# A change to a kernel

A Trainium2 kernel in raw Bass. Each change is traced through the code before it is run; then its result is given, and at the end why.

## The inputs

From the reference program:

~~~python
D_MODEL = 1024
BATCH = 1
SEQ = 512
DEPTH = 1
DEC_BATCH = 8
DEC_SEQ = 16
PAST_LEN = 512
CHUNK = 64
Q_BLOCK = 128
A_HEADS = 4
A_DH = D_MODEL // 16
A_DV = 2 * A_DH
A_WIDTH = A_HEADS * A_DV
G_HEADS = 4
G_DK = D_MODEL // 16
G_DV = D_MODEL // 8
G_WIDTH = G_HEADS * G_DV
G_RANK = 16
G_TAU = 16.0
MIX_WIDTH = A_WIDTH + G_WIDTH
SPLIT_SIZES = (A_HEADS * 2 * A_DH, A_HEADS * 2 * A_DH, A_WIDTH, G_HEADS * G_DK, G_HEADS * G_DK, G_WIDTH, G_RANK, G_WIDTH)
IN_WIDTH = 3088
N_GROUPS = 4
EXPERTS_PER_GROUP = 8
N_EXPERTS = N_GROUPS * EXPERTS_PER_GROUP
TOP_K_INNER = 2
D_EXPERT = D_MODEL // 4
EPS = 1e-6
kernel_name = 'hymba_diffattn_gla_hmoe_stream_step'
_drawn_inputs = setup_inputs
def setup_inputs(seed: int = 0) -> dict:
    key = jax.random.key(seed)
    ks = jax.random.split(key, 26)
    f32 = jnp.float32
    def nrm(k, shape, scale):
        return jax.random.normal(k, shape, f32) * scale
    def gain(k, shape):
        return 1.0 + 0.02 * jax.random.normal(k, shape, f32)
    return {
        'x_prompt': nrm(ks[0], (BATCH, SEQ, D_MODEL), 1.0),
        'x_sample': nrm(ks[1], (DEC_BATCH, DEC_SEQ, D_MODEL), 1.0),
        'cache_k': nrm(ks[2], (DEPTH, DEC_BATCH, PAST_LEN, A_HEADS, 2, A_DH), 1.0),
        'cache_v': nrm(ks[3], (DEPTH, DEC_BATCH, PAST_LEN, A_HEADS, A_DV), 1.0),
        'state_gla': nrm(ks[4], (DEPTH, DEC_BATCH, G_HEADS, G_DK, G_DV), 1.0),
        'norm1_gain': gain(ks[5], (DEPTH, D_MODEL)),
        'w_in': nrm(ks[6], (DEPTH, D_MODEL, IN_WIDTH), D_MODEL ** -0.5),
        'a_q_gain': gain(ks[7], (DEPTH, A_DH)),
        'a_k_gain': gain(ks[8], (DEPTH, A_DH)),
        'lambda_q1': nrm(ks[9], (DEPTH, A_DH), 0.1),
        'lambda_k1': nrm(ks[10], (DEPTH, A_DH), 0.1),
        'lambda_q2': nrm(ks[11], (DEPTH, A_DH), 0.1),
        'lambda_k2': nrm(ks[12], (DEPTH, A_DH), 0.1),
        'a_out_gain': gain(ks[13], (DEPTH, A_DV)),
        'w_a2': nrm(ks[14], (DEPTH, G_RANK, G_HEADS * G_DK), G_RANK ** -0.5),
        'b_a': nrm(ks[15], (DEPTH, G_HEADS * G_DK), 0.1),
        'g_out_gain': gain(ks[16], (DEPTH, G_DV)),
        'w_out': nrm(ks[17], (DEPTH, MIX_WIDTH, D_MODEL), MIX_WIDTH ** -0.5),
        'norm2_gain': gain(ks[18], (DEPTH, D_MODEL)),
        'w_group': nrm(ks[19], (DEPTH, D_MODEL, N_GROUPS), D_MODEL ** -0.5),
        'b_group': nrm(ks[20], (DEPTH, N_GROUPS), 0.01),
        'w_erouter': nrm(ks[21], (DEPTH, D_MODEL, N_EXPERTS), D_MODEL ** -0.5),
        'b_erouter': nrm(ks[22], (DEPTH, N_EXPERTS), 0.01),
        'w_gate': nrm(ks[23], (DEPTH, N_EXPERTS, D_MODEL, D_EXPERT), D_MODEL ** -0.5),
        'w_up': nrm(ks[24], (DEPTH, N_EXPERTS, D_MODEL, D_EXPERT), D_MODEL ** -0.5),
        'w_down': nrm(ks[25], (DEPTH, N_EXPERTS, D_EXPERT, D_MODEL), D_EXPERT ** -0.5),
    }
def setup_inputs(seed=0):
    import zlib
    import numpy as np
    out = dict(_drawn_inputs(seed))
    spreads = {}
    factors = {'a_q_gain': 2.796,
     'a_k_gain': 2.78,
     'lambda_q1': 2.744,
     'lambda_k1': 6.165,
     'b_group': 4.62,
     'b_erouter': 5.695}
    for name, (base, spread) in spreads.items():
        noise = np.random.default_rng([zlib.crc32(name.encode()), seed]).standard_normal(out[name].shape)
        drawn = base * np.exp(spread * noise) if base else spread * noise
        out[name] = __import__('jax').numpy.asarray(drawn.astype(out[name].dtype))
    for name, factor in factors.items():
        out[name] = (out[name] * factor).astype(out[name].dtype)
    return out
~~~

## The kernel

This version passes the check below. Parts that the changes do not touch are left out, as marked.

~~~python
from contextlib import ExitStack
import concourse.bass as bass
from concourse import mybir
F32 = mybir.dt.float32
F32R = mybir.dt.float32r
I32 = mybir.dt.int32
U32 = mybir.dt.uint32
ALU = mybir.AluOpType
ACT = mybir.ActivationFunctionType
AX = mybir.AxisListType
P = 128
D = 1024
DC = D // P
NT = 5
NP = 4
CHUNK = 64
NB = 8
Q = 16
PAST = 512
H = 4
DH = 64
DV = 128
RANK = 16
EPS = 1e-6
LAM_INIT = 0.8 - 0.6 * 1.0
NG = 4
EPG = 8
NE = NG * EPG
FE = 256
CAP = 64
PAIRS = NE // 2
ROUNDS = NT * P // CAP
SLOTS = NE * CAP
GU_W = DC * 2 * FE
DN_W = 2 * D
EXP_W = GU_W + DN_W
CW = NT * 512
NEG = -1e30
C_G, C_GV, C_GR, C_K, C_Q, C_V = range(6)
def build(nc, x, cache_kt, cache_v, state, w_main, w_ga, w_a2b, w_out, cols, k_gain, lam, w_r, b_r,
          w_gu, w_dn, y_out, k_out, v_out, sp_out, ss_out, hn_dram, ye_dram):
    ctx = ExitStack()
    with ctx:
        def sb(name, shape, dt=F32):
            return ctx.enter_context(nc.sbuf_tensor(name, shape, dt))
        def sem(name):
            return ctx.enter_context(nc.semaphore(name))
        bank = [ctx.enter_context(nc.psum_tensor(f"bank{i}", [P, 512], F32)) for i in range(8)]
        X = sb("X", [P, NT, D])
        def overlay(name, words):
            with nc.sbuf_tensor(f"{name}_r", [P, words], F32R) as r:
                pass
            return r, sb(name, [P, words])
        Zpad_r, Zpad = overlay("Zpad", EXP_W - 2 * CW + 6 * CW)
        hbuf_r, hbuf = overlay("hbuf", DC * NT * P)
        W_r, W = overlay("W", 8192)
        G_r, G = overlay("G", 8192)
        R0_r, R0 = overlay("R0", EXP_W)
        Z0 = EXP_W - 2 * CW
        def z(c, i, a=0, b=512):
            o = Z0 + c * CW + i * 512
            return Zpad[:, o + a:o + b]
        def zall(c):
            return Zpad[:, Z0 + c * CW:Z0 + (c + 1) * CW]
        ident = sb("ident", [P, P])
        tri64 = sb("tri64", [P, P])
        tri16 = sb("tri16", [P, P])
        strict = sb("strict", [P, P])
        ones = sb("ones", [P, P])
        iota128 = sb("iota128", [P, P])
        iota_i = sb("iota_i", [P, P], I32)
        desc_i = sb("desc_i", [P, EPG], I32)
        desc = sb("desc", [P, EPG])
        thr = sb("thr", [P, ROUNDS - 1])
        tok_i = sb("tok_i", [P, NT], I32)
        tok = sb("tok", [P, NT])
        bmask = sb("bmask", [P, NB])
        C0 = sb("C0", [P, H * Q])
        C1 = sb("C1", [P, H * Q])
        Cm = sb("Cm", [P, H * Q])
        Cb = sb("Cb", [P, 2, P])
        mA = sb("mA", [P, P])
        mB = sb("mB", [P, CHUNK])
        epsc = sb("epsc", [P, 1])
        colt = sb("colt", [P, 2 * DC + 3])
        g1, g2 = colt[:, 0:DC], colt[:, DC:2 * DC]
        qg, ag, gg = colt[:, 16:17], colt[:, 17:18], colt[:, 18:19]
        ag8 = sb("ag8", [P, 1])
        kg = sb("kg", [P, DH])
        wr = sb("wr", [P, DC, NG + NE])
        br = sb("br", [P, NG + NE])
        ssx = sb("ssx", [P, NT])
        stdx = sb("stdx", [P, NT])
# ... lines 94 to 129 left out
        HW = DC // 2 * 512
# ... lines 131 to 151 left out
        AT = R0[:, 0:2560].rearrange("p (i h e t) -> p i h e t", i=NT, h=2, e=2)
        qz = R0[:, 2560:4608].rearrange("p (h b t) -> p h b t", h=2, b=NB)
        S = R0[:, 4864:5120].rearrange("p (h v) -> p h v", h=2)
        tmpS = [R0[:, 5120 + k * 512:5632 + k * 512].rearrange("p (b h v) -> p b h v", b=2, h=2) for k in range(2)]
        NER = 3
        E = [[G[:, (2 * k + m) * 512:(2 * k + m + 1) * 512] for m in range(2)] for k in range(NER)]
        PT = [G[:, 3072 + k * 640:3712 + k * 640] for k in range(2)]
        enew = G[:, 4352:5376].rearrange("p (b t) -> p b t", b=NB)
        qbd = G[:, 5376:6400].rearrange("p (b h m q) -> p b h m q", b=NB, h=H, m=2)
        NKV = 5
        Kc = [r.rearrange("p (h t) -> p h t", h=H) for r in
              (W[:, 0:2048], W[:, 4096:6144], R0[:, 0:2048], Zpad[:, 0:2048], R0[:, 4096:6144])]
        Vc = [r.rearrange("p (j n) -> p j n", j=4) for r in
              (W[:, 2048:4096], W[:, 6144:8192], R0[:, 2048:4096], Zpad[:, 2048:4096], Zpad[:, 4096:6144])]
        wo = W[:, :].rearrange("p (c n) -> p c n", c=DC)
        WO_ORDER = (0, 4, 2, 6)
        woL = W_r[:, :].rearrange("p (c n) -> p c n", c=DC)
        KR0 = Z0 + C_K * CW
        woH = {0: [(0, 3 * 512, Zpad_r[:, KR0:KR0 + 3 * 512]), (3 * 512, 512, G_r[:, 11 * 512:12 * 512])],
               4: [(0, 2 * D, R0_r[:, 4 * D:6 * D])], 2: [(0, 2 * D, R0_r[:, 0:2 * D])],
               6: [(0, 2 * D, R0_r[:, 2 * D:4 * D])]}
        def wo_high_of(c0, o):
            for a, n, place in woH[c0]:
                if a <= o < a + n:
                    return place[:, o - a:o - a + 512]
        mixH = G_r[:, 0:DC * NT * P].rearrange("p (c t) -> p c t", c=DC)
        mixL = hbuf_r[:, :].rearrange("p (c t) -> p c t", c=DC)
        hn = [G[:, 6144 + k * D:6144 + (k + 1) * D] for k in range(2)]
        GR0 = Z0 + C_GR * CW
        h2T = [Zpad[:, GR0 + k * D:GR0 + (k + 1) * D].rearrange("p (c t) -> p c t", c=DC) for k in range(2)]
        at = [GR0 + 2048]
        def tmp(n):
            at[0] += n
            assert at[0] <= GR0 + CW
            return Zpad[:, at[0] - n:at[0]]
        NL = NG + NE
        Lg = tmp(NT * NL).rearrange("p (i n) -> p i n", i=NT)
        at[0] = GR0
        gmax = tmp(NT)
        ge = tmp(NT * NG).rearrange("p (i g) -> p i g", i=NT)
        gs = tmp(NT)
        goh = tmp(NT * NG).rearrange("p (i g) -> p i g", i=NT)
        gm2 = tmp(NT)
        egs = tmp(NT * NE).rearrange("p (i g e) -> p i g e", i=NT, g=NG)
        esel = [tmp(NT * EPG).rearrange("p (i e) -> p i e", i=NT) for _ in range(2)]
        oh = [tmp(NT * EPG).rearrange("p (i e) -> p i e", i=NT) for _ in range(2)]
        mk = tmp(2 * NT).rearrange("p (k i) -> p k i", k=2)
        mk2 = tmp(NT)
        dm = tmp(NT)
        den = tmp(NT)
        M = tmp(2 * NT * NE).rearrange("p (k i g e) -> p k i g e", k=2, i=NT, g=NG)
        Ms = tmp((NT + 1) * NE)
        rk = tmp(2 * NT).rearrange("p (k i) -> p k i", k=2)
        pk = tmp(2 * NT).rearrange("p (k i) -> p k i", k=2)
        rn = tmp(2 * NT).rearrange("p (k i) -> p k i", k=2)
        loc = tmp(2 * NT).rearrange("p (k i) -> p k i", k=2)
        qk = tmp(2 * NT).rearrange("p (k i) -> p k i", k=2)
        cmpr = tmp(2 * NT * (ROUNDS - 1)).rearrange("p (m j) -> p m j", m=2 * NT)
        mprod = tmp(2 * NT * NE).rearrange("p (k n) -> p k n", k=2)
        Mp = tmp(4 * NT * PAIRS).rearrange("p (a k i n) -> p a k i n", a=2, k=2, i=NT)
        rmask = tmp(2 * NT).rearrange("p (k i) -> p k i", k=2)
        none = tmp(2 * (PAIRS + 1))
        cnt = tmp(1)
        ovf_f = tmp(1)
        assert at[0] <= GR0 + 2048
        OH0 = KR0
        Rt = hbuf[:, 0:4 * NT * (PAIRS + 1)].rearrange("p (k i a n) -> p k i a n", k=2, i=NT, a=2)
        OH = Zpad[:, OH0:OH0 + 1280].rearrange("p (n s) -> p n s", n=2 * NT)
        ebuf = [R0[:, :], Zpad[:, 0:EXP_W], Zpad[:, Z0 + 6 * CW - EXP_W:], G[:, 0:EXP_W]]
        egu = [e[:, 0:GU_W].rearrange("p (c n) -> p c n", c=DC) for e in ebuf]
        edn = [e[:, GU_W:EXP_W].rearrange("p (f n) -> p f n", f=2) for e in ebuf]
        gu4 = hbuf[:, D:D + GU_W].rearrange("p (c n) -> p c n", c=DC)
        dn4 = G[:, EXP_W:EXP_W + DN_W].rearrange("p (f n) -> p f n", f=2)
        NXS = 2
        xs = [W[:, k * D:(k + 1) * D] for k in range(NXS)]
        xsT = [W[:, (2 + k) * D:(3 + k) * D].rearrange("p (c s) -> p c s", c=DC) for k in range(2)]
        ysb = [W[:, (4 + k) * D:(5 + k) * D] for k in range(2)]
        sil = [W[:, (6 + k) * D:(6 + k) * D + FE] for k in range(2)]
        hs = [W[:, (6 + k) * D + 256:(6 + k) * D + 256 + FE] for k in range(2)]
        hTs = [W[:, (6 + k) * D + 512:(6 + k) * D + 768].rearrange("p (f s) -> p f s", f=2) for k in range(2)]
        NYG = 3
        yg = [R0[:, k * 2 * D:(k + 1) * 2 * D] for k in range(NYG)]
        ld_x = [sem(f"ld_x{i}") for i in range(NT)]
        ld_cols = sem("ld_cols")
        ld_small = sem("ld_small")
        ld_win = [sem(f"ld_win{k}") for k in range(2)]
# ... lines 238 to 240 left out
        woH_ready = sem("woH_ready")
        woL_ready = sem("woL_ready")
        mixH_ready = sem("mixH_ready")
        mixL_ready = sem("mixL_ready")
        ld_gu = [sem(f"ld_gu{k}") for k in range(4)]
        ld_dn = [sem(f"ld_dn{k}") for k in range(4)]
        pool_step = sem("pool_step")
        pool_seen = sem("pool_seen")
        consts = sem("consts")
        dve_step = sem("dve_step")
        act_step = sem("act_step")
        ssq1 = sem("ssq1")
        std1 = sem("std1")
        rstd1 = sem("rstd1")
        xn_ready = sem("xn_ready")
        xT_done = sem("xT_done")
        hT_ready = sem("hT_ready")
        ga_done = sem("ga_done")
        wgaH_ready = sem("wgaH_ready")
        wgaL_ready = sem("wgaL_ready")
        gaT_ready = sem("gaT_ready")
        pre_done = sem("pre_done")
        gabs_ready = sem("gabs_ready")
        gln_ready = sem("gln_ready")
        la_ready = sem("la_ready")
        lam_mid = sem("lam_mid")
        lam_exp = sem("lam_exp")
        hH_ready = sem("hH_ready")
        hL_ready = sem("hL_ready")
        wH_ready = sem("wH_ready")
        wL_ready = sem("wL_ready")
        half_done = sem("half_done")
        proj_done = sem("proj_done")
        z_free = sem("z_free")
        kqss_ready = sem("kqss_ready")
        kqstd = sem("kqstd")
        k_ready = sem("k_ready")
# ... lines 278 to 363 left out
        def gu_rows(e):
            return w_gu[bass.ds(e * P, P), :].rearrange("p (c n) -> p c n", c=DC)
        def dn_rows(e):
            return w_dn[bass.ds(e * P, P), :].rearrange("p (f n) -> p f n", f=2)
        @block.sync
        def _(sp):
# ... lines 370 to 380 left out
            def w_half(c, k):
                sp.dma_start(win[k], w_main[bass.ds(c * P, P), k * HW:(k + 1) * HW]).then_inc(ld_win[k], 16)
# ... lines 383 to 425 left out
            def experts(g0, g, k0=0):
                for k in range(k0, 4):
                    if k % 2 == 0 or k == k0:
                        sp.wait_ge(gu_done, (g0 + g) * 2 + k // 2 - 1)
                    sp.dma_start(egu[k], gu_rows(g * 4 + k)).then_inc(ld_gu[k], 16)
                for k in range(k0, 4):
                    if k % 2 == 0 or k == k0:
                        sp.wait_ge(dn_done, (g0 + g) * 2 + k // 2 - 1)
                    sp.dma_start(edn[k], dn_rows(g * 4 + k)).then_inc(ld_dn[k], 16)
# ... lines 435 to 438 left out
            with sp.If(sp.value_load(ovf[0:1, 0:1]) > 0):
# ... lines 440 to 442 left out
                for k in range(2):
                    sp.wait_ge(st_y[k], ROUNDS * (PAIRS // 2) * 16)
            for k in range(2):
                sp.wait_ge(st_y[k], PAIRS // 2 * 16)
            sp.wait_ge(dn_done, PAIRS)
            for i in range(NT):
                if i >= NYG:
# ... lines 450 to 455 left out
        def _(pool):
            n = [0]
            def step(ins):
                n[0] += 1
                ins.then_inc(pool_step, 1)
                pool.wait_ge(pool_step, n[0])
# ... lines 462 to 528 left out
            def pairs(r):
                def seen():
                    if not isinstance(r, int):
                        pool.sem_inc(pool_seen, 1)
                def scatter(p):
                    pool.wait_ge(ysb_ready, r * 2 * PAIRS + 2 * (p + 1))
                    seen()
                    pool.indirect_dma_start(
                        out=ye_dram, out_offset=bass.IndirectOffsetOnAxis(ap=dst[:, p:p + 1], axis=0),
                        in_=ysb[p % 2], in_offset=None, bounds_check=2 * NT * P - 1, oob_is_err=False,
                    ).then_inc(st_y[p % 2], 16)
                pool.wait_ge(idx_ready, r + 1)
                seen()
                for p in range(PAIRS + 1):
                    if p >= NXS:
                        pool.wait_ge(xsT_done, r * 2 * (PAIRS + 1) + 2 * (p - NXS + 1))
                        seen()
                    pool.indirect_dma_start(
                        out=xs[p % NXS], out_offset=None, in_=hn_dram,
                        in_offset=bass.IndirectOffsetOnAxis(ap=idx[:, p:p + 1], axis=0),
                        bounds_check=NT * P - 1, oob_is_err=False,
                    ).then_inc(gath[p % NXS], 16)
                    if p >= 3:
                        scatter(p - 3)
                for p in range(PAIRS - 2, PAIRS):
                    scatter(p)
            pairs(0)
            pool.wait_ge(ovf_ready, 1)
            with pool.If(pool.value_load(ovf[0:1, 0:1]) > 0):
                with pool.Fori(1, ROUNDS) as r:
                    pool.wait_ge(xsT_done, r * 2 * (PAIRS + 1))
                    pairs(r)
        @block.scalar
        def _(act):
            n = [0]
            def step(ins):
                n[0] += 1
                ins.then_inc(act_step, 1)
                act.wait_ge(act_step, n[0])
            act.wait_ge(consts, 1)
            act.wait_ge(ld_cols, 16)
            def root(i):
                act.wait_ge(ssq1, i + 1)
                act.activation(stdx[:, i:i + 1], ssx[:, i:i + 1], ACT.Sqrt, bias=epsc[:, 0:1],
                               scale=1.0 / D).then_inc(std1, 1)
            def h_high(i):
                act.wait_ge(hT_ready, 2 * i + 2)
                act.activation(hH[:, :, i, :], hT[:, :, i, :], ACT.Copy).then_inc(hH_ready, 1)
            def w_high(c, k):
                act.wait_ge(ld_win[k], (c + 1) * 16)
                act.activation(wH[k], win[k], ACT.Copy).then_inc(wH_ready, 1)
            root(0)
            for i in range(NT):
                if i + 1 < NT:
                    root(i + 1)
                act.wait_ge(rstd1, i + 1)
                if i >= 2:
                    act.wait_ge(xT_done, 2 * (i - 1))
                act.activation(xn[i % 2], X[:, i, :], ACT.Copy, scale=rx[:, i:i + 1]).then_inc(xn_ready, 1)
                if i >= 1:
                    h_high(i - 1)
# ... lines 590 to 595 left out
            act.wait_ge(ld_small, 6 * 16)
            act.activation(wgaH, wga, ACT.Copy).then_inc(wgaH_ready, 1)
            act.wait_ge(lam_mid, 1)
            act.activation(lexp[:, :], lsum[:, :], ACT.Exp).then_inc(lam_exp, 1)
            def evac(c, n_before, i):
                act.wait_ge(proj_done, n_before + i + 1)
                o = c * CW + (Z0 + i * 512)
                act.activation(Zpad[:, bass.ds(o, 512)], bank[i][:, :], ACT.Copy).then_inc(z_free, 1)
            def chunk(c):
                for i in range(2):
                    evac(c, NT * c, i)
                w_high(c + 1, 0)
                for i in range(2, NT):
                    evac(c, NT * c, i)
                w_high(c + 1, 1)
# ... lines 611 to 625 left out
            for k in range(3):
                w = 2 if k < 2 else 1
                act.activation(bT[:, :, 256 * k:256 * k + 128 * w].rearrange("p h (i t) -> p i h t", i=w),
                               bank[5 + k][:, 0:256 * w].rearrange("p (i h t) -> p i h t", i=w, h=2),
                               ACT.Copy).then_inc(b_ready, 1)
            act.wait_ge(b_ready, 3)
            act.activation(em[:, :, 0:8], bT[:, :, 0:512].rearrange("p h (c t) -> p h c t", c=8)[:, :, :, 31],
# ... lines 633 to 638 left out
            for i in range(NT):
                act.wait_ge(qkT_done, NT + i + 1)
                act.activation(qT[:, :, i * P:(i + 1) * P],
                               bank[(NT + i) % 4][:, :].rearrange("p (h t) -> p h t", h=H),
                               ACT.Copy, scale=qg).then_inc(qT_ready, 1)
            for i in range(NT):
                act.wait_ge(ktok_done, i + 1)
                act.activation(ktok[:, i, :], bank[6 + i % 2][:, 0:256], ACT.Copy).then_inc(ktok_ready, 1)
            act.wait_ge(z_free, 7 * NT)
            act.activation(zall(C_GR), zall(C_GR), ACT.Silu).then_inc(silu_ready, 1)
# ... lines 649 to 655 left out
            NI = len(items)
            act.wait_ge(st_states, 2 * 16)
            def exps(m):
                i, h = items[m]
                L = (i + 1) * P
                act.wait_ge(nm_ready, m + 1)
                if m >= NER:
                    act.wait_ge(pt_done, m - NER + 1)
                if m >= 2:
                    act.wait_ge(p_ready, m - 1)
                for mm in range(2):
                    act.activation(E[m % NER][mm][:, 0:L], bank[2 * (m % 2) + mm][:, 0:L], ACT.Exp,
                                   bias=nm[:, m % 2, mm:mm + 1], scale=DH ** -0.5,
                                   accum_out=es[:, m % 2, mm:mm + 1]).then_inc(e_ready, 1)
            def pts(m):
                i, h = items[m]
                L = (i + 1) * P
                act.wait_ge(pt_done, m + 1)
                if m >= 2:
                    act.wait_ge(o_done, m - 1)
                act.activation(PT[m % 2][:, 0:L], bank[4 + m % 2][:, 0:L], ACT.Copy).then_inc(pt_ready, 1)
            def osq(i, src, done, value):
                act.wait_ge(done, value)
                for h in range(H):
                    step(act.activation(junk[:, :], src[:, h * P:(h + 1) * P], ACT.Square,
                                        accum_out=sso[:, i, h:h + 1]))
                act.nop().then_inc(o_sq, 1)
# ... lines 683 to 705 left out
            def d_pts(b):
                act.wait_ge(d_pt_done, b + 1)
                if b >= 2:
                    act.wait_ge(d_pv_done, b - 1)
                act.activation(PT[b % 2][:, 0:512], bank[4 + b % 2][:, :], ACT.Copy).then_inc(d_pt_ready, 1)
                act.activation(PT[b % 2][:, 512:640], bank[7][:, 0:P], ACT.Copy).then_inc(d_pt_ready, 1)
            def wo_high(n):
                act.wait_ge(ld_x[n], 2 * 16)
# ... lines 714 to 724 left out
            def mix_g(i):
                act.wait_ge(mT_done, 2 * i + 2)
                act.activation(mixT[:, H:2 * H, i * P:(i + 1) * P],
                               bank[2 * (i % 2) + 1][:, :].rearrange("p (c t) -> p c t", c=H),
                               ACT.Copy, scale=gg).then_inc(mT_g, 1)
                act.wait_ge(mT_g, i + 1)
                act.wait_ge(mT_a, i + 1)
                act.activation(mixH[:, :, i * P:(i + 1) * P], mixT[:, :, i * P:(i + 1) * P],
                               ACT.Copy).then_inc(mixH_ready, 1)
            act.wait_ge(o_sq, NP)
            act.wait_ge(go_sq, NT)
# ... lines 736 to 755 left out
            for i in range(NT):
# ... lines 757 to 760 left out
                if i >= 2:
                    act.wait_ge(st_hn[i % 2], 16 * (i // 2))
                    act.wait_ge(h2_done, 2 * (i - 1))
                act.activation(hn[i % 2], X[:, i, :], ACT.Copy, scale=r2[:, i:i + 1]).then_inc(hn_ready, 1)
            act.wait_ge(gexp_in, 1)
            act.activation(ge, ge, ACT.Exp).then_inc(gexp_out, 1)
            act.wait_ge(gexp_in, 2)
            act.activation(dm, dm, ACT.Exp).then_inc(gexp_out, 1)
            def silu(r, g, q):
                act.wait_ge(gu_done, (r * 8 + g) * 2 + q + 1)
                act.activation(sil[q], bank[2 + q][:, 0:FE], ACT.Silu).then_inc(sil_ready, 1)
            def hidden(r, g, q):
                act.wait_ge(hT_done, (r * 8 + g) * 2 + q + 1)
                act.activation(hTs[q].rearrange("p f s -> p (f s)"), bank[2 + q][:, 0:FE], ACT.Copy).then_inc(hTs_ready, 1)
            def rows(r, g, q, first):
                act.wait_ge(dn_done, (r * 8 + g) * 2 + q + 1)
                if not first:
                    act.wait_ge(st_y[q], (r * 8 + g) * 16)
                for hf in range(2):
                    act.activation(ysb[q][:, hf * 512:(hf + 1) * 512], bank[4 + 2 * q + hf][:, :],
                                   ACT.Copy).then_inc(ysb_ready, 1)
            def group(r, g, first=False):
                for q in range(2):
                    silu(r, g, q)
                    hidden(r, g, q)
                for q in range(2):
                    rows(r, g, q, first)
# ... lines 788 to 800 left out
        def _(dve):
            n = [0]
            def step(ins):
                n[0] += 1
                ins.then_inc(dve_step, 1)
                dve.wait_ge(dve_step, n[0])
            def bc(ap, shape):
                return ap.unsqueeze(len(ap.shape)).broadcast_to(shape)
            def squares(i):
                dve.wait_ge(ld_x[i], 16)
                if i:
                    dve.wait_ge(ssq1, i)
                dve.tensor_tensor_reduce(out=xjunk, in0=X[:, i, :], in1=X[:, i, :], scale=1.0, scalar=0.0,
                                         op0=ALU.mult, op1=ALU.add, accum_out=ssx[:, i:i + 1]).then_inc(ssq1, 1)
            def hT_out(i):
                for q in range(2):
                    dve.wait_ge(xT_done, 2 * i + q + 1)
                    ins = dve.tensor_tensor(hT[:, 4 * q:4 * q + 4, i, :],
                                            bank[2 * (i % 2) + q][:, :].rearrange("p (c t) -> p c t", c=4),
                                            bc(g1[:, 4 * q:4 * q + 4], [P, 4, P]), ALU.mult)
                    ins.then_inc(hT_ready, 1)
            def h_low(i):
                dve.wait_ge(hH_ready, i + 1)
                dve.tensor_tensor(hL[:, :, i, :], hT[:, :, i, :], hH[:, :, i, :].bitcast(F32),
                                  ALU.subtract).then_inc(hL_ready, 1)
            def w_low(c, k):
                dve.wait_ge(wH_ready, 2 * c + k + 1)
                dve.tensor_tensor(wL[k], win[k], wH[k].bitcast(F32), ALU.subtract).then_inc(wL_ready, 1)
# ... lines 829 to 916 left out
            def stream_operands():
                for hp in range(2):
                    dve.tensor_copy(bass.AP(qz.tensor, qz[:, hp, 0, 0:Q].offset, [qz.ap[0], [P + Q, NB], [1, Q]]),
                                    qt[:, hp, 512:640].rearrange("p (b t) -> p b t", b=NB)).then_inc(qz_ready, 1)
                dve.wait_ge(ld_state, 16)
                for hp in range(2):
                    dve.tensor_tensor(Ss[:, :, hp, :], S0[:, :, hp, :], bc(em[:, hp, 8:16], [P, NB, DV]),
                                      ALU.mult).then_inc(Ss_ready, 1)
                dve.wait_ge(ktok_ready, NT)
                for b in range(NB):
                    dve.tensor_scalar(kz[:, b, :], ktok[:, NP, :], bmask[:, b:b + 1], None, ALU.mult).then_inc(kz_ready, 1)
            def masked(i):
                tri = tri64 if i < NP else tri16
                for h2 in range(2):
                    dve.wait_ge(sc_done, 2 * i + h2 + 1)
                    for hp in range(2):
                        ins = dve.copy_predicated(AT[:, i, hp, h2, :], tri[:, :].bitcast(U32),
                                                  bank[6 + h2][:, hp * P:(hp + 1) * P])
                    ins.then_inc(AT_ready, 1)
# ... lines 936 to 959 left out
            def go_out(i):
                dve.wait_ge(go_sq, i + 1)
                dve.wait_ge(silu_ready, 1)
                gv = z(C_GR, i).rearrange("p (h e v) -> p h e v", h=2, e=2)
                for h2 in range(2):
                    ins = dve.tensor_tensor(gv[:, :, h2, :], gv[:, :, h2, :],
                                            bank[2 * (i % 2) + h2][:, 0:256].rearrange("p (h v) -> p h v", h=2), ALU.mult)
                    ins.then_inc(go_ready, 1)
# ... lines 968 to 993 left out
            NI = len(items)
            def maxes(m):
                i, h = items[m]
                L = (i + 1) * P
                dve.wait_ge(s_done, m + 1)
                if m >= 2:
                    dve.wait_ge(e_ready, 2 * (m - 1))
                for mm in range(2):
                    ins = dve.tensor_reduce(mx[:, m % 2, mm:mm + 1], bank[2 * (m % 2) + mm][:, 0:L], AX.X, ALU.max)
                step(ins)
                dve.tensor_scalar(nm[:, m % 2, :], mx[:, m % 2, :], -DH ** -0.5, None, ALU.mult).then_inc(nm_ready, 1)
            def combine(m):
                i, h = items[m]
                L = (i + 1) * P
                e0, e1 = E[m % NER][0][:, 0:L], E[m % NER][1][:, 0:L]
                dve.wait_ge(e_ready, 2 * m + 2)
                step(dve.reciprocal(ri[:, m % 2, :], es[:, m % 2, :]))
                step(dve.tensor_scalar(e1, e1, ri[:, m % 2, 1:2], nlam[:, 0:1], ALU.mult, ALU.mult))
                dve.scalar_tensor_tensor(out=e0, in0=e0, scalar=ri[:, m % 2, 0:1], in1=e1,
                                         op0=ALU.mult, op1=ALU.add).then_inc(p_ready, 1)
            def ao_out(i, src):
                dve.wait_ge(o_sq, i + 1)
                dve.tensor_copy(z(C_Q, i), src[:, :]).then_inc(ao_ready, 1)
# ... lines 1017 to 1032 left out
            def d_max(b):
                dve.wait_ge(d_s_done, b + 1)
                if b >= 2:
                    dve.wait_ge(d_e_ready, 2 * (b - 1))
                dve.tensor_reduce(mx[:, b % 2, 0:1], bank[2 * (b % 2)][:, :], AX.X, ALU.max)
                step(dve.tensor_reduce(mx[:, b % 2, 1:2], bank[2 * (b % 2) + 1][:, 0:Q], AX.X, ALU.max))
                dve.tensor_scalar(nm[:, b % 2, 0:1], mx[:, b % 2, 0:1], mx[:, b % 2, 1:2], -DH ** -0.5,
                                  ALU.max, ALU.mult).then_inc(d_nm_ready, 1)
            def d_comb(b):
                dve.wait_ge(d_e_ready, 2 * b + 2)
                if b >= 2:
                    dve.wait_ge(d_pt_done, b - 1)
                step(dve.tensor_tensor(ri[:, b % 2, 0:1], es[:, b % 2, 0:1], es[:, b % 2, 1:2], ALU.add))
                step(dve.reciprocal(ri[:, b % 2, 1:2], ri[:, b % 2, 0:1]))
                cv = Cb[:, b % 2, :].rearrange("p (h e q) -> p h e q", h=H, e=2)[:, :, b % 2, :]
                dve.tensor_scalar(cv, Cm[:, :].rearrange("p (h q) -> p h q", h=H), ri[:, b % 2, 1:2], None,
                                  ALU.mult).then_inc(cb_ready, 1)
            def normed(n):
                i, gla = (n // 2, n % 2) if n < 2 * NP else (NP, 2 * NP + 1 - n)
                c, a = (C_GR, H) if gla else (C_Q, 0)
                v = z(c, i).rearrange("p (h v) -> p h v", h=H)
                dve.tensor_tensor(v, v, bc(ro[:, i, a:a + H], [P, H, DV]), ALU.mult).then_inc(mix_ready, 1)
            def wo_low(n):
                dve.wait_ge(woH_ready, n + 1)
                c = WO_ORDER[n]
                for a, w, place in woH[c]:
                    part = slice(c * D + a, c * D + a + w)
                    ins = dve.tensor_tensor(W_r[:, part], W[:, part], place.bitcast(F32), ALU.subtract)
                ins.then_inc(woL_ready, 1)
# ... lines 1062 to 1100 left out
            def h2_out(i):
                for q in range(2):
                    dve.wait_ge(h2_done, 2 * i + q + 1)
                    if i >= 2:
                        dve.wait_ge(lg_done, i - 1)
                    dve.tensor_tensor(h2T[i % 2][:, 4 * q:4 * q + 4, :],
                                      bank[q][:, :].rearrange("p (c t) -> p c t", c=4),
                                      bc(g2[:, 4 * q:4 * q + 4], [P, 4, P]), ALU.mult).then_inc(h2_ready, 1)
            for i in range(NT):
                for hf in range(2):
                    dve.wait_ge(out_done, 2 * i + hf + 1)
                    ins = dve.tensor_tensor(X[:, i, hf * 512:(hf + 1) * 512], X[:, i, hf * 512:(hf + 1) * 512],
                                            bank[4 + 2 * (i % 2) + hf][:, :], ALU.add)
                    ins.then_inc(x2_ready, 1)
                dve.wait_ge(x2_ready, 2 * i + 2)
                if i >= 2:
                    dve.wait_ge(st_hn[i % 2], 16 * (i // 2))
                    dve.wait_ge(h2_done, 2 * (i - 1))
                dve.tensor_tensor_reduce(out=hn[i % 2], in0=X[:, i, :], in1=X[:, i, :], scale=1.0, scalar=0.0,
                                         op0=ALU.mult, op1=ALU.add, accum_out=ss2[:, i:i + 1]).then_inc(ssq2, 1)
                dve.wait_ge(std2, i + 1)
                dve.reciprocal(r2[:, i:i + 1], st2[:, i:i + 1]).then_inc(rstd2, 1)
                h2_out(i)
            step(dve.memset(Rt, 0.0))
            dve.wait_ge(lg_done, NT)
            step(dve.memset(Ms[:, NT * NE:], 0.0))
            step(dve.tensor_tensor(Lg, bank[3][:, 0:NT * NL].rearrange("p (i n) -> p i n", i=NT),
                                   br[:, :].unsqueeze(1).broadcast_to([P, NT, NL]), ALU.add))
            gl4 = Lg[:, :, 0:NG]
            ev = Lg[:, :, NG:NL].rearrange("p i (g e) -> p i g e", g=NG)
            def first_max(val, mxout, ohout, m2, w):
                step(dve.tensor_reduce(mxout, val, AX.X, ALU.max))
                step(dve.tensor_tensor(ohout, val, bc(mxout, [P, NT, w]), ALU.is_equal))
                step(dve.tensor_tensor(ohout, ohout, desc[:, 0:w].unsqueeze(1).broadcast_to([P, NT, w]), ALU.mult))
                step(dve.tensor_reduce(m2, ohout, AX.X, ALU.max))
                step(dve.tensor_tensor(ohout, ohout, bc(m2, [P, NT, w]), ALU.is_equal))
            first_max(gl4, gmax, goh, gm2, NG)
            dve.tensor_tensor(ge, gl4, bc(gmax, [P, NT, NG]), ALU.subtract).then_inc(gexp_in, 1)
            step(dve.tensor_tensor(egs, ev, bc(goh, [P, NT, NG, EPG]), ALU.mult))
            step(dve.tensor_reduce(esel[0], egs.rearrange("p i g e -> p i e g"), AX.X, ALU.add))
            first_max(esel[0], mk[:, 0], oh[0], mk2, EPG)
            step(dve.scalar_tensor_tensor(out=esel[1], in0=oh[0], scalar=NEG, in1=esel[0], op0=ALU.mult, op1=ALU.add))
            first_max(esel[1], mk[:, 1], oh[1], mk2, EPG)
            dve.tensor_tensor(dm, mk[:, 1], mk[:, 0], ALU.subtract).then_inc(gexp_in, 1)
# ... lines 1145 to 1148 left out
            Mf = M.rearrange("p k i g e -> p k (i g e)")
            dve.tensor_tensor(Ms[:, 0:NT * NE], Mf[:, 0], Mf[:, 1], ALU.add).then_inc(m_ready, 1)
            dve.wait_ge(gexp_out, 2)
            step(dve.tensor_reduce(gs, ge, AX.X, ALU.add))
# ... lines 1153 to 1160 left out
            for k in range(2):
                ins = dve.tensor_tensor(Mp[:, 0, k], Mp[:, 1, k], bc(tk[:, 0, k, :], [P, NT, PAIRS]), ALU.mult)
            step(ins)
            for k in range(2):
                ins = dve.tensor_tensor(Mp[:, 1, k], Mp[:, 1, k], bc(tk[:, 1, k, :], [P, NT, PAIRS]), ALU.mult)
            step(ins)
            dve.wait_ge(rank_done, 1)
            step(dve.tensor_tensor(mprod, Mf, bank[0][:, 0:NT * NE].unsqueeze(1).broadcast_to([P, 2, NT * NE]),
                                   ALU.mult))
            step(dve.tensor_reduce(rk, mprod.rearrange("p k (i n) -> p k i n", i=NT), AX.X, ALU.add))
# ... lines 1171 to 1178 left out
            TS = 4
            def tables(r, later):
                def tstep(k, ins):
                    ins.then_inc(tab_step, 1)
                    dve.wait_ge(tab_step, r * TS + k)
                if later:
                    for q in range(2):
                        dve.wait_ge(st_y[q], r * (PAIRS // 2 * 16))
                tstep(1, dve.tensor_scalar(rmask, rn, cur[:, 0:1], None, ALU.is_equal))
                tstep(2, dve.tensor_scalar(cur[:, :], cur[:, :], 1.0, None, ALU.add))
                for a in range(2):
                    for k in range(2):
                        ins = dve.tensor_tensor(Rt[:, k, :, a, 0:PAIRS], Mp[:, a, k], bc(rmask[:, k], [P, NT, PAIRS]),
                                                ALU.mult)
                tstep(3, ins)
                dve.nop().then_inc(tab_in, 1)
                if not later:
                    step(dve.tensor_scalar(ovf_f, cnt, float(CAP), None, ALU.is_gt))
                    dve.tensor_copy(ovf[:, :], ovf_f).then_inc(ovf_ready, 1)
                dve.wait_ge(tab_done, r + 1)
                n1 = PAIRS + 1
                tstep(4, dve.tensor_scalar(none, bank[0][:, 0:2 * n1], 0.0, 4096.0, ALU.is_equal, ALU.mult))
                for t, a in ((dst, n1), (idx, 0)):
                    ins = dve.scalar_tensor_tensor(out=t[:, :], in0=bank[0][:, a:a + n1], scalar=-1.0,
                                                   in1=none[:, a:a + n1], op0=ALU.add, op1=ALU.add)
                ins.then_inc(idx_ready, 1)
            def xsT_out(r, p, q):
                for hf in range(2):
                    dve.wait_ge(xsT_done, r * 2 * (PAIRS + 1) + 2 * p + hf + 1)
                    dve.tensor_tensor(xsT[q][:, 4 * hf:4 * hf + 4, :],
                                      bank[hf][:, :].rearrange("p (c s) -> p c s", c=4),
                                      bc(g2[:, 4 * hf:4 * hf + 4], [P, 4, P]), ALU.mult).then_inc(xsT_ready, 1)
            def gated(r, g, q):
                dve.wait_ge(sil_ready, (r * 8 + g) * 2 + q + 1)
                dve.tensor_tensor(hs[q], sil[q], bank[2 + q][:, FE:2 * FE], ALU.mult).then_inc(h_ready, 1)
            def moe(r, later):
                tables(r, later)
                xsT_out(r, 0, 0)
                with dve.Fori(0, NE // 4) as g:
                    gated(r, g, 0)
                    xsT_out(r, 2 * g + 1, 1)
                    gated(r, g, 1)
                    xsT_out(r, 2 * g + 2, 0)
# ... lines 1222 to 1235 left out
        def _(pe):
            pe.wait_ge(consts, 1)
            for i in range(NT):
# ... lines 1239 to 1241 left out
                for q in range(2):
# ... lines 1243 to 1245 left out
                    ins.then_inc(xT_done, 1)
            def z_chunk(c, first=False):
                for k in range(2):
                    pe.wait_ge(wL_ready, 2 * c + k + 1)
# ... lines 1250 to 1307 left out
            def g_tr(i):
                if i == 0:
                    pe.wait_ge(z_free, 5 + 30)
                    pe.wait_ge(b_ready, 3)
                if i >= 2:
                    pe.wait_ge(gqk_ready, 2 * (i - 1))
                for t in range(4):
                    ins = pe.transpose(bank[4 + i % 2][:, t * P:(t + 1) * P], z(C_G, i, t * P, (t + 1) * P), ident[:, :])
                ins.then_inc(gT_done, 1)
            def ktok_tr(i):
                pe.wait_ge(gqk_ready, 2 * i + 2)
                if i >= 2:
                    pe.wait_ge(ktok_ready, i - 1)
                for hp in range(2):
                    ins = pe.transpose(bank[6 + i % 2][:, hp * P:(hp + 1) * P], kt[:, hp, i * P:(i + 1) * P], ident[:, :])
                ins.then_inc(ktok_done, 1)
# ... lines 1324 to 1328 left out
            def scores(i):
                if i == 0:
                    pe.wait_ge(ktok_ready, NT)
                else:
                    pe.wait_ge(AT_ready, 2 * i)
                for h2 in range(2):
                    rows = slice(64 * h2, 64 * h2 + 64)
                    for hp in range(2):
                        ins = pe.matmul(bank[6 + h2][:, hp * P:(hp + 1) * P], kt[rows, hp, i * P:(i + 1) * P],
                                        qt[rows, hp, i * P:(i + 1) * P], start=True, stop=True)
                    ins.then_inc(sc_done, 1)
# ... lines 1340 to 1411 left out
            NI = len(items)
            def att_scores(m):
                i, h = items[m]
                L = (i + 1) * P
# ... lines 1416 to 1428 left out
            def att_pt(m):
                i, h = items[m]
                pe.wait_ge(p_ready, m + 1)
                if m >= 2:
                    pe.wait_ge(pt_ready, m - 1)
                else:
                    pe.wait_ge(ss_ready, 1)
                for j in range(i + 1):
                    ins = pe.transpose(bank[4 + m % 2][:, j * P:(j + 1) * P], E[m % NER][0][:, j * P:(j + 1) * P],
                                       ident[:, :])
                ins.then_inc(pt_done, 1)
            def att_pv(m):
                i, h = items[m]
                pe.wait_ge(pt_ready, m + 1)
                if h == 0 and i >= 2:
                    pe.wait_ge(o_sq, i - 1)
                    pe.wait_ge(ao_ready, i - 1)
                for j in range(i + 1):
                    ins = pe.matmul(bank[6 + i % 2][:, h * P:(h + 1) * P], PT[m % 2][:, j * P:(j + 1) * P],
                                    z(C_V, j, h * P, (h + 1) * P), start=(j == 0), stop=(j == i))
                ins.then_inc(o_done, 1)
# ... lines 1450 to 1472 left out
            def d_pt(b):
# ... lines 1474 to 1484 left out
                else:
                    pe.wait_ge(d_pt_ready, 2 * b)
                pe.matmul(bank[7][:, 0:P], enew[:, b, :], Cb[:, b % 2, :], start=True, stop=True).then_inc(d_pt_done, 1)
            def d_pv(b):
                pe.wait_ge(d_pt_ready, 2 * b + 2)
                pe.wait_ge(ld_v[b % NKV], 16 * (b // NKV + 1))
                for j in range(5):
                    for h in range(H):
                        rhs = Vc[b % NKV][:, j, h * P:(h + 1) * P] if j < 4 else z(C_V, NP, h * P, (h + 1) * P)
                        o = j * P + 32 * h
                        ins = pe.matmul(bank[6][32 * h:32 * h + 32, (b // 2) * P:(b // 2 + 1) * P],
                                        PT[b % 2][:, o:o + 32], rhs, start=(b % 2 == 0 and j == 0),
                                        stop=(b % 2 == 1 and j == 4), tile_position=(0, 32 * h), skip_group_check=True)
                ins.then_inc(d_pv_done, 1)
# ... lines 1499 to 1505 left out
            def mix_tr(i):
                for q, c in ((0, C_Q), (1, C_GR)):
                    pe.wait_ge(mix_ready, 2 * i + q + 1 if i < NP else 2 * NT)
                    if i >= 2:
                        pe.wait_ge(mT_a, i - 1)
                        pe.wait_ge(mT_g, i - 1)
                    for h in range(H):
                        ins = pe.transpose(bank[2 * (i % 2) + q][:, h * P:(h + 1) * P], z(c, i, h * P, (h + 1) * P),
                                           ident[:, :])
                    ins.then_inc(mT_done, 1)
            def out_proj(i, hf):
                if hf == 0:
                    pe.wait_ge(mixL_ready, i + 1)
                if i == 1:
                    pe.wait_ge(o_sq, NT)
                    pe.wait_ge(ao_ready, NT)
                if i >= 2:
                    pe.wait_ge(x2_ready, 2 * (i - 2) + hf + 1)
                out = bank[4 + 2 * (i % 2) + hf][:, :]
                ts, cols = slice(i * P, (i + 1) * P), slice(hf * 512, (hf + 1) * 512)
                for n, c0 in enumerate(WO_ORDER):
                    if i == 0 and hf == 0:
                        pe.wait_ge(woL_ready, n + 1)
                    for j in range(2):
                        wh = wo_high_of(c0, j * D + hf * 512)
                        pe.matmul(out, mixH[:, c0 + j, ts], wh, start=(n == 0 and j == 0), stop=False)
                        pe.matmul(out, mixH[:, c0 + j, ts], woL[:, c0 + j, cols], start=False, stop=False)
                        ins = pe.matmul(out, mixL[:, c0 + j, ts], wh, start=False, stop=(n == 3 and j == 1))
                ins.then_inc(out_done, 1)
            def h2_tr(i):
                pe.wait_ge(hn_ready, i + 1)
                if i == 0:
                    pe.wait_ge(mT_a, NT)
                    pe.wait_ge(mT_g, NT)
                for q in range(2):
                    if i >= 1:
                        pe.wait_ge(h2_ready, 2 * (i - 1) + q + 1)
                    for c in range(4):
                        ins = pe.transpose(bank[q][:, c * P:(c + 1) * P], hn[i % 2][:, (4 * q + c) * P:(4 * q + c + 1) * P],
                                           ident[:, :])
                    ins.then_inc(h2_done, 1)
            def router(i):
                pe.wait_ge(h2_ready, 2 * i + 2)
                for c in range(DC):
                    ins = pe.matmul(bank[3][:, i * NL:(i + 1) * NL], h2T[i % 2][:, c, :], wr[:, c, :],
                                    start=(c == 0), stop=(c == DC - 1))
                ins.then_inc(lg_done, 1)
            mix_tr(0)
            mix_tr(1)
            out_proj(0, 0)
            mix_tr(2)
            out_proj(0, 1)
            mix_tr(3)
            mix_tr(4)
            out_proj(1, 0)
            out_proj(1, 1)
            h2_tr(0)
            for i in range(1, NT):
                if i + 1 < NT:
                    out_proj(i + 1, 0)
                if i == 1:
                    router(0)
                h2_tr(i)
                if i + 1 < NT:
                    out_proj(i + 1, 1)
                router(i)
            pe.wait_ge(m_ready, 1)
            pe.matmul(bank[0][:, 0:(NT + 1) * NE], strict[:, :], Ms, start=True, stop=False, skip_group_check=True)
            for d in range(1, NT + 1):
                ins = pe.matmul(bank[0][:, d * NE:(NT + 1) * NE], ones[:, :], Ms[:, 0:(NT + 1 - d) * NE],
                                start=False, stop=(d == NT), skip_group_check=True)
            ins.then_inc(rank_done, 1)
            def tables(r):
                pe.wait_ge(tab_in, r + 1)
                for m in range(2 * NT):
                    ins = pe.matmul(bank[0][:, 0:2 * (PAIRS + 1)], OH[:, m, :],
                                    Rt[:, m // NT, m % NT].rearrange("p a n -> p (a n)"), start=(m == 0),
                                    stop=(m == 2 * NT - 1))
                ins.then_inc(tab_done, 1)
            def xs_tr(r, p, q, half_p):
                pe.wait_ge(gath[q], (r * (PAIRS // 2 + 1 - q) + half_p + 1) * 16)
                for hf in range(2):
                    if not (isinstance(p, int) and isinstance(r, int) and p == 0 and r == 0):
                        pe.wait_ge(xsT_ready, (r * (PAIRS + 1) + p) * 2 + hf - 1)
                    for c in range(4):
                        ins = pe.transpose(bank[hf][:, c * P:(c + 1) * P],
                                           xs[q][:, (4 * hf + c) * P:(4 * hf + c + 1) * P], ident[:, :])
                    ins.then_inc(xsT_done, 1)
            def gate_up(r, g, q, early=False):
                wgu = [gu4 if early and j == 0 else egu[2 * q + j] for j in range(2)]
                for j in range(2):
                    pe.wait_ge(ld_gu[2 * q + j], (r * 8 + g + 1) * 16)
                pe.wait_ge(xsT_ready, (r * (PAIRS + 1) + 2 * g + q + 1) * 2)
                for c in range(DC):
                    for j in range(2):
                        ins = pe.matmul(bank[2 + q][CAP * j:CAP * j + CAP, :], xsT[q][:, c, j * CAP:(j + 1) * CAP],
                                        wgu[j][:, c, :], start=(c == 0), stop=(c == DC - 1),
                                        tile_position=(0, CAP * j))
                ins.then_inc(gu_done, 1)
            def hidden_tr(r, g, q):
                pe.wait_ge(h_ready, (r * 8 + g) * 2 + q + 1)
                for f in range(2):
                    ins = pe.transpose(bank[2 + q][:, f * P:(f + 1) * P], hs[q][:, f * P:(f + 1) * P], ident[:, :])
                ins.then_inc(hT_done, 1)
            def down_proj(r, g, q, first, early=False):
                wdn = [dn4 if early and j == 0 else edn[2 * q + j] for j in range(2)]
                pe.wait_ge(hTs_ready, (r * 8 + g) * 2 + q + 1)
                for j in range(2):
                    pe.wait_ge(ld_dn[2 * q + j], (r * 8 + g + 1) * 16)
                if not first:
                    pe.wait_ge(ysb_ready, r * 2 * PAIRS + g * 4 + 2 * q - 2)
                for hf in range(2):
                    for f in range(2):
# ... lines 1619 to 1623 left out
                ins.then_inc(dn_done, 1)
            def group(r, g, first=False, early=False):
                gate_up(r, g, 0, early)
                xs_tr(r, 2 * g + 1, 1, g)
                hidden_tr(r, g, 0)
                gate_up(r, g, 1)
                down_proj(r, g, 0, first, early)
                xs_tr(r, 2 * g + 2, 0, g + 1)
                hidden_tr(r, g, 1)
                down_proj(r, g, 1, first)
# ... lines 1634 to 1646 left out
_OUTS = [("y_out", (NT, P, D)), ("k_out", (NT, P, 512)), ("v_out", (NT, P, 512)),
         ("sp_out", (P, 2, DV)), ("ss_out", (P, NB, 2, DV))]
def kernel(x_prompt, x_sample, cache_k, cache_v, state_gla, norm1_gain, w_in, a_q_gain, a_k_gain,
# ... lines 1650 to 1654 left out
    def rows(w):
        return w.reshape(-1, P, w.shape[-1]).transpose(1, 0, 2)
# ... lines 1657 to 1666 left out
    ins = {
        "x": x,
        "cache_kt": np.asarray(cache_k)[0].transpose(0, 3, 4, 2, 1).reshape(NB, P, H, PAST),
        "cache_v": np.asarray(cache_v)[0].reshape(NB, 4, P, 512).transpose(0, 2, 1, 3),
        "state": np.asarray(state_gla)[0].reshape(NB, 2, P, DV).transpose(2, 0, 1, 3),
        "w_main": np.stack([rows(c) for c in chunks]).reshape(6 * P, DC * 512),
# ... lines 1673 to 1687 left out
    for name, a in ins.items():
        a = np.ascontiguousarray(a)
        arrays[f"in_{name}"] = a
        args.append(nc.dram_tensor(f"in_{name}", a.shape, F32, kind="ExternalInput").ap())
    for name, shape in _OUTS:
        args.append(nc.dram_tensor(name, shape, F32, kind="ExternalOutput").ap())
    args.append(nc.dram_tensor("hn_dram", (NT * P, D), F32, kind="Internal").ap())
    args.append(nc.dram_tensor("ye_dram", (2 * NT * P, D), F32, kind="Internal").ap())
# ... lines 1696 to 1706 left out
~~~

## The check

Each version is built for the chip and then run in the instruction-level simulator with its race detector on. The run must end, and the outputs must be finite and agree with the reference within bounds. A version can fail by a data race, a semaphore race, a deadlock, NaN or inf, wrong values, a read of memory that it has not written, or a refusal by the build. The simulator fills memory that was never written with NaN and refuses most reads of bytes that still belong to an earlier tile.

## Change 1, to the kernel above

~~~diff
--- before.py
+++ after.py
@@ -67,6 +67,8 @@
         tri16 = sb("tri16", [P, P])
         strict = sb("strict", [P, P])
         ones = sb("ones", [P, P])
+        strict_r = sb("strict_r", [P, P], F32R)
+        ones_r = sb("ones_r", [P, P], F32R)
         iota128 = sb("iota128", [P, P])
         iota_i = sb("iota_i", [P, P], I32)
         desc_i = sb("desc_i", [P, EPG], I32)
@@ -200,7 +202,8 @@
         dm = tmp(NT)
         den = tmp(NT)
         M = tmp(2 * NT * NE).rearrange("p (k i g e) -> p k i g e", k=2, i=NT, g=NG)
-        Ms = tmp((NT + 1) * NE)
+        at[0] += (NT + 1) * NE
+        Ms = Zpad_r[:, at[0] - (NT + 1) * NE:at[0]]
         rk = tmp(2 * NT).rearrange("p (k i) -> p k i", k=2)
         pk = tmp(2 * NT).rearrange("p (k i) -> p k i", k=2)
         rn = tmp(2 * NT).rearrange("p (k i) -> p k i", k=2)
@@ -215,8 +218,8 @@
         ovf_f = tmp(1)
         assert at[0] <= GR0 + 2048
         OH0 = KR0
-        Rt = hbuf[:, 0:4 * NT * (PAIRS + 1)].rearrange("p (k i a n) -> p k i a n", k=2, i=NT, a=2)
-        OH = Zpad[:, OH0:OH0 + 1280].rearrange("p (n s) -> p n s", n=2 * NT)
+        Rt = hbuf_r[:, 0:4 * NT * (PAIRS + 1)].rearrange("p (k i a n) -> p k i a n", k=2, i=NT, a=2)
+        OH = Zpad_r[:, OH0:OH0 + 1280].rearrange("p (n s) -> p n s", n=2 * NT)
         ebuf = [R0[:, :], Zpad[:, 0:EXP_W], Zpad[:, Z0 + 6 * CW - EXP_W:], G[:, 0:EXP_W]]
         egu = [e[:, 0:GU_W].rearrange("p (c n) -> p c n", c=DC) for e in ebuf]
         edn = [e[:, GU_W:EXP_W].rearrange("p (f n) -> p f n", f=2) for e in ebuf]
@@ -256,6 +259,7 @@
         xT_done = sem("xT_done")
         hT_ready = sem("hT_ready")
         ga_done = sem("ga_done")
+        masks_ready = sem("masks_ready")
         wgaH_ready = sem("wgaH_ready")
         wgaL_ready = sem("wgaL_ready")
         gaT_ready = sem("gaT_ready")
@@ -566,6 +570,8 @@
                 ins.then_inc(act_step, 1)
                 act.wait_ge(act_step, n[0])
             act.wait_ge(consts, 1)
+            act.activation(strict_r[:, :], strict[:, :], ACT.Copy).then_inc(masks_ready, 1)
+            act.activation(ones_r[:, :], ones[:, :], ACT.Copy).then_inc(masks_ready, 1)
             act.wait_ge(ld_cols, 16)
             def root(i):
                 act.wait_ge(ssq1, i + 1)
@@ -1569,10 +1575,12 @@
                 if i + 1 < NT:
                     out_proj(i + 1, 1)
                 router(i)
+            pe.wait_ge(masks_ready, 2)
             pe.wait_ge(m_ready, 1)
-            pe.matmul(bank[0][:, 0:(NT + 1) * NE], strict[:, :], Ms, start=True, stop=False, skip_group_check=True)
+            pe.matmul(bank[0][:, 0:(NT + 1) * NE], strict_r[:, :], Ms, start=True, stop=False,
+                      skip_group_check=True)
             for d in range(1, NT + 1):
-                ins = pe.matmul(bank[0][:, d * NE:(NT + 1) * NE], ones[:, :], Ms[:, 0:(NT + 1 - d) * NE],
+                ins = pe.matmul(bank[0][:, d * NE:(NT + 1) * NE], ones_r[:, :], Ms[:, 0:(NT + 1 - d) * NE],
                                 start=False, stop=(d == NT), skip_group_check=True)
             ins.then_inc(rank_done, 1)
             def tables(r):
~~~

### Trace

1. The hunks in order.
   - New tensors `strict_r` and `ones_r`, [P, P] F32R, 512 B per partition each.
   - `Ms` becomes a slice of `Zpad_r`, with `at[0]` advanced by hand.
   - `Rt` moves from `hbuf` to `hbuf_r`, and `OH` from `Zpad` to `Zpad_r`.
   - New semaphore `masks_ready`.
   - Two ACT copies after `act.wait_ge(consts, 1)`, each incrementing `masks_ready`.
   - PE adds `pe.wait_ge(masks_ready, 2)` and reads `strict_r`, `ones_r` and the F32R `Ms` into `bank[0]`. The `tables` matmuls keep their text but now receive F32R `OH` and `Rt`.

2. Do the new views name the same bytes? `overlay` opens an F32R tensor of `words` words, leaves its context, and at once allocates an F32 tensor of the same size, so the two share an address. `Ms`: `at[0] += 192`, then `Zpad_r[:, at[0] - 192:at[0]]`. The old `tmp` returned `Zpad[:, at[0]-n:at[0]]` after the same advance. Later offsets for `rk`, `pk` and the others are unchanged, and the later `assert at[0] <= GR0 + 2048` covers the skipped inner one. `Rt` is 4·5·17 = 340 words from 0, and `OH` is 1280 words from KR0, as 10 blocks of 128. `gu4` begins at word D = 1024, clear of `Rt`. No byte moved.

3. Space. The large tensors are X 5120, Zpad 6144 + 4·2560 = 16384, hbuf 5120, W 8192, G 8192 and R0 6144 words, together 49152 words = 196608 B. The Trainium skill's SBUF page gives about 208 KiB usable, leaving about 16,200 B. The printed small tensors are seven [P, P] at 3584 B, C0/C1/Cm 768, Cb 1024, mA 512, mB 256, wr 1152, kg 256, br 144, and the remaining short ones about 300, in all near 8 KB. About 8.4 KB remains for the names in left-out lines 94 to 129. The growth is 1024 B. The total cannot be formed exactly, so this stays a small open risk.

4. Who writes `strict_r` and `ones_r` before PE reads them? ACT: `act.activation(strict_r[:, :], strict[:, :], ACT.Copy).then_inc(masks_ready, 1)`, then the same for `ones_r`. Their sources are built in lines partly left out; ACT waits for `consts`, the semaphore that PE also takes before using constants. Whether `strict` is finished before that increment is not printed. PE's printed direct wait for the same masks was that same `consts`. PE waits for 2, the sum of both copies, so an early count of 1 cannot release it. The increments sit on the activations themselves, so they mean completion.

5. Could `masks_ready` be a semaphore race or deadlock? It has two increments, both from ACT in queue order, and one wait, for the final total. No clear appears. The copies come before any ACT wait other than `consts`, and need nothing from PE. PE reaches its wait after `router(NT-1)`, long after. It closes.

6. `Ms` writers: `dve.memset(Ms[:, NT * NE:], 0.0)` fills words 160 to 191, followed by a `step`. `dve.tensor_tensor(Ms[:, 0:NT * NE], ...)` fills 0 to 159 and increments `m_ready`. DVE waits on the memset's `dve_step` before that add, so `m_ready` at 1 covers all 192 words. PE reads 192 for the strict product, then 0:160 for d=1, 0:96 for d=3, and 0:32 for d=5. All are written, under the F32R name.

7. Operand pairing: does a matmul mix F32 with F32R? Strict pass: `strict_r` with `Ms`. Ones passes: `ones_r` with `Ms`. Tables: `OH` with `Rt`, both changed. Every pair is F32R on both sides, like `mixH` with `wh` in `out_proj`. Widths are 192, 160, 128, 96, 64, 32, and 34 for the tables, all within one bank.

8. Is a memset to F32R legal? Two exist: on `Ms[:, NT * NE:]` and on `Rt`. Activation copies and DVE `tensor_tensor` write F32R in the printed passing code, for example `hL` and `W_r`, but no printed memset does. The Trainium skill does not say that a memset refuses this dtype. The value is zero, unaffected by rounding. This remains the main uncertainty, for a builder rule that no printed line shows.

9. Are the numbers exact at reduced precision? `Ms` holds counts of 0 or 1 per expert, and the masks are 0 and 1. The rank sum is integers up to 640 accumulated as FP32 in PSUM. `OH` appears to be a slot one-hot, its writer being in left-out lines. `Rt` carries `Mp * tk` under `rmask`. `idx` and `dst` subtract 1 from the sum and have bounds 639 and 1279, so entries reach 640 and 1280. 1280 is 5·256 and an odd neighbour such as 1279 needs 11 significant bits. The kernel's high and low splits show that F32R keeps fewer bits than FP32; the Trainium skill does not give the width. A format with at least 11 significant bits holds every entry exactly. With one nonzero product per slot, the sum is then exact.

10. `Rt` across rounds. The memset zeroes all 340 words, including column 16 of each 17. Then `tables` rewrites columns 0:16, `tstep(3, ins)` waits, and the following nop raises `tab_in`. Every column PE reads is written. For round 1, DVE reaches the rewrite after waiting for `tab_done` of round 0. Ordering is unchanged by the view.

11. PSUM accumulation: the strict matmul with `start=True` covers 192 columns, and the later ones add to subranges on all 128 partitions. The 2 KiB bank's bits are cleared once and set for all 192 columns, so every later product adds. Flags are unchanged.

12. Neighbours: the ACT copies precede `root(0)` and share no bytes with it. Other readers of `Ms` or `OH` in left-out lines would see the same bytes through the F32R name. Weighing it, the riskiest access is the zero fill written as F32R and then read by the matmul; for ordering it is closed by `step` and `m_ready`, for legality it is unproven but unopposed. The remaining doubts are that fill and the unseen space total. The forecast is a pass.

Verdict before the run: it passes the check (chance of passing: 66 in 100).

### Result

The version was refused by the build.

~~~text
AssertionError: memset: ap has dtype dt.float32r, which MEMSET cannot write (the compiler back end fails NEFF generation with NCC_IXCG864, an ISA check); memset a float32 bitcast of the access pattern instead, ap.bitcast(dt.float32), which fills it with the constant's float32 bits (a float32r matmul truncates the low 12 mantissa bits of whatever the tile holds)
  line 1704, in kernel: build(nc, *args)
  line 806, in build: @block.vector
  line 1130, in _: step(dve.memset(Rt, 0.0))
~~~

## Trying a fix

Step 8 found this fault. The message names `step(dve.memset(Rt, 0.0))`: `Rt` now carries dt.float32r, which MEMSET cannot write. The `Ms[:, NT * NE:]` memset has the same slip. Both need a float32 bitcast of the destination, while the matmuls keep the F32R views.

~~~diff
--- before.py
+++ after.py
@@ -1128,7 +1128,7 @@
                 dve.reciprocal(r2[:, i:i + 1], st2[:, i:i + 1]).then_inc(rstd2, 1)
                 h2_out(i)
-            step(dve.memset(Rt, 0.0))
+            step(dve.memset(Rt.bitcast(F32), 0.0))
             dve.wait_ge(lg_done, NT)
-            step(dve.memset(Ms[:, NT * NE:], 0.0))
+            step(dve.memset(Ms[:, NT * NE:].bitcast(F32), 0.0))
             step(dve.tensor_tensor(Lg, bank[3][:, 0:NT * NL].rearrange("p (i n) -> p i n", i=NT),
                                    br[:, :].unsqueeze(1).broadcast_to([P, NT, NL]), ALU.add))
~~~

The bitcasts name the same bytes at the same word size, and zero survives truncation exactly; the destinations are now float32, as the message asks, so both fills become legal. The `step` waits and semaphore counts stay as they were. The fault may have hidden another: the writer of `OH` is in left-out lines, a rule may demand an F32R producer for matmul operands, and the SBUF total was checked only in part. A pass is clearly more likely. Chance of passing: 83 in 100.

The patched version passed the check.

The run confirms that the patched version builds and passes the check; it was not run on a chip. The patch cures the fault for the check, adds no wait and keeps every F32R operand of the change. Both changed lines ran together, so no run tests the `Ms` line by itself, but the message's rule covers that fill too, since `Ms` is a slice of `Zpad_r`. The try's "Step 8 found this fault" says too much: step 8 named the lines and the doubt, but did not find the rule. The writer of `OH`, which the forecast left open, raised no refusal.

## Why change 1 failed

The rule that decides the case comes from the build's message: a MEMSET may not write an F32R access pattern. `overlay` declares `hbuf_r` and `Zpad_r` as F32R, and the change took both views from them. Before it, the same two fills were protected by their F32 views: `Rt` came from `hbuf`, and `Ms` from `tmp`, which slices `Zpad`.

On a chip. The build refuses this version, so no program exists and nothing reaches a chip.

The trace in hindsight. Step 8 stood at the right lines, "Two exist: on `Ms[:, NT * NE:]` and on `Rt`", and saw that no printed memset writes F32R. It then rested on having found no rule against it, and step 12 turned that into "unproven but unopposed". The absence of a rule was taken as permission.

The evidence step 8 offered concerns other instructions: a `tensor_tensor` writing F32R, as into `W_r`, says nothing of MEMSET. Its example `hL` was also unsupported, since the dtype of `hL` is not printed. The printed code showed that both fills had been given F32 views and that this change altered their dtype, so the opcode needed its own check.

Step 10's "The memset zeroes all 340 words" took the `Rt` fill as legal after step 8 had left it open, and step 6's "All are written, under the F32R name" did the same for the `Ms` fill before step 8 had asked. The space doubt of step 3 was not a fault: the patched version keeps both new tensors and passes.

To carry over. When a change retypes a buffer to F32R for the matmul, list every instruction that writes it and check each opcode's right to write that dtype; a MEMSET may not write an F32R access pattern, which a float32 bitcast cures here, whatever copies and `tensor_tensor` may do.
